# A change to a kernel

A Trainium2 kernel in Tile. Each change is traced through the code before it is run; then its result is given, and at the end why.

## The inputs

From the reference program:

~~~python
D_MODEL = 2048
BATCH = 1
SEQ = 256
DEPTH = 1
DEC_BATCH = 8
DEC_SEQ = 1
PAST_LEN = 2048
PAGE_SIZE = 128
MIX_WIDTH = D_MODEL
HEAD_DIM = 64
ATTN_WIDTH = MIX_WIDTH // 2
N_HEADS = ATTN_WIDTH // HEAD_DIM
N_KV_HEADS = max(1, N_HEADS // 8)
GRP = N_HEADS // N_KV_HEADS
WINDOW = 128
SSM_WIDTH = MIX_WIDTH - ATTN_WIDTH
SSM_CH_GROUP = 16
SSM_GROUPS = SSM_WIDTH // SSM_CH_GROUP
SSM_STATE = 64
D_FF = -(-8 * D_MODEL // (3 * 256)) * 256
PLE_DIM = 256
Q_WIDTH = N_HEADS * HEAD_DIM
KV_WIDTH = N_KV_HEADS * HEAD_DIM
IN_WIDTH = Q_WIDTH + 2 * KV_WIDTH + SSM_WIDTH
NORM_EPS = 1e-6
NEG_INF = -1e30
kernel_name = 'hymba_swa_sink_s5_decoder_step'
~~~

The reference program's inputs, by name, type and shape:

~~~text
x_prompt: float32 [1, 256, 2048]
x_sample: float32 [8, 1, 2048]
cache_k: float32 [1, 8, 128, 2, 64]
cache_v: float32 [1, 8, 128, 2, 64]
state_ssm_re: float32 [1, 8, 64, 64]
state_ssm_im: float32 [1, 8, 64, 64]
p_prompt: float32 [1, 1, 256, 256]
p_sample: float32 [1, 8, 1, 256]
g_pre_mix: float32 [1, 2048]
w_in: float32 [1, 2048, 2304]
attn_sinks: float32 [1, 16]
ssm_a_re: float32 [1, 64, 64]
ssm_a_im: float32 [1, 64, 64]
ssm_log_dt: float32 [1, 64]
ssm_b_re: float32 [1, 64, 64, 16]
ssm_b_im: float32 [1, 64, 64, 16]
ssm_c_re: float32 [1, 64, 16, 64]
ssm_c_im: float32 [1, 64, 16, 64]
ssm_d: float32 [1, 64, 16]
ssm_w_glu: float32 [1, 64, 16, 32]
g_attn_out: float32 [1, 1024]
g_ssm_out: float32 [1, 1024]
w_out: float32 [1, 2048, 2048]
g_post_mix: float32 [1, 2048]
g_pre_ffn: float32 [1, 2048]
w_gate_up: float32 [1, 2048, 11264]
w_down: float32 [1, 5632, 2048]
g_post_ffn: float32 [1, 2048]
w_ple_gate: float32 [1, 2048, 2048]
w_ple_proj: float32 [1, 256, 2048]
~~~

## The kernel

This version passes the check below. Parts that the changes do not touch are left out, as marked.

~~~python
import math
from contextlib import ExitStack
import numpy as np
import concourse.bass as bass
import concourse.tile as tile
from concourse import mybir
F32 = mybir.dt.float32
F32R = mybir.dt.float32r
I32 = mybir.dt.int32
ACTF = mybir.ActivationFunctionType
ALU = mybir.AluOpType
AX = mybir.AxisListType
P = 128
D = 2048
KD = D // P
T = 264
NP_ = 256
ND = 8
HD = 64
NH = 16
GRP = 8
DFF = 5632
KF = DFF // P
NGL = 32
EPS = 1e-6
LOOK = 2
NRAW = 4
NT2 = 1
NWARM = 14
NNAT = 6
PRIO = {"at": 2, "w": 3, "y": 3, "glu": 2, "x": 1, "g": 1, "set": 0, "xs": 3, "epi": 0, "nx": -1}
LEAD = [-1, 0.4, 8, 8]
ACC0, ACCU = 3, 10
RES = {"acc": ACC0, "bk": 8 - ACC0, "ws": 1, "yt": 1, "wt": 1, "X": 1, "sc": 1, "xt": 1, "ht": 1, "q": 2, "ut": 1, "ptt": 1, "sqa": 1, "gl": 1,
       "glu": 1, "sqo": 2, "io": 5, "gs": 2, "yo": 2, "sq": 2, "nrm": 1, "so": 2, "raw": NRAW, "wh": LOOK + 2, "wl": LOOK + 1}
def stream_plan():
    b = []
    def chunks(name, ms, nk):
        for m in ms:
            b.extend((name, m, k) for k in range(nk))
    def together(name, ms, nk):
        for k in range(nk):
            b.extend((name, m, k) for m in ms)
    together("in", [0, 4], 16)
    chunks("in", [1, 5, 2, 6, 3, 7, 8, 9] + list(range(10, 18)), 16)
    chunks("oa", range(16), 8)
    chunks("os", range(16), 8)
    chunks("pp", range(8), 2)
    together("gu", EARLY["gu"], 16)
    chunks("gu", [m for f in range(3, KF) for m in (f, KF + f) if m not in EARLY["gu"]], 16)
    chunks("dn", range(16), KF)
    chunks("pp", range(8, 16), 2)
    together("pg", EARLY["pg"], 16)
    chunks("pg", [m for m in range(16) if m not in EARLY["pg"]], 16)
    return [b[i:i + 8] for i in range(0, len(b), 8)]
EARLY = {"gu": (0, KF, 1, KF + 1, 2, KF + 2), "pg": (0, 1, 2, 3, 4, 5)}
UNITS = stream_plan()
NUNITS = len(UNITS)
NK = {"in": 16, "oa": 8, "os": 8, "pp": 2, "gu": 16, "dn": 44, "pg": 16}
class Pace:
    LAT = {"pe": 0.25, "dve": 0.22, "act": 0.24, "pool": 0.3, "sp": 0.0}
    def __init__(self):
        self.t = {"pe": 0.0, "dve": 0.0, "act": 0.0, "pool": 0.0, "sp": 0.0}
        self.link = 0.0
        self.table = None
        self.ev = {}
        self.tasks = []
        self.res = {n: [0.0] * c for n, c in RES.items()}
        self.cur = "pe"
    def use(self, eng, us):
        self.t[eng] += us
    def move(self, nbytes):
        self.t["sp"] += 0.5
        self.link = max(self.link, self.t["sp"] + 0.65) + nbytes / 350e3
    def sig(self, name, eng):
        self.ev[name] = self.link + 1.3 if eng == "sp" else self.t[eng] + self.LAT[eng]
    def rel(self, name, n=1):
        t = self.link + 1.3 if self.cur == "sp" else self.t[self.cur] + self.LAT[self.cur]
        self.res[name] = sorted(self.res[name] + [t] * n)
    def add(self, gen, ready=0.0, prio=5):
        task = {"g": gen, "ready": ready, "prio": prio, "n": len(self.tasks)}
        if self._advance(task):
            self.tasks.append(task)
    def _advance(self, task):
        try:
            r = next(task["g"])
        except StopIteration:
            return False
        eng, evs = r if isinstance(r, tuple) else (r, ())
        evs = [evs] if isinstance(evs, str) else list(evs)
        task["eng"], task["evs"] = eng, [e for e in evs if e[0] != "+"]
        task["res"] = [(n, int(c or 1)) for n, _, c in (e[1:].partition(":") for e in evs if e[0] == "+")]
        return True
    def run(self):
        while self.tasks:
            best = {}
            for task in self.tasks:
                if any(e not in self.ev for e in task["evs"]) or any(len(self.res[n]) < c for n, c in task["res"]):
                    continue
                eng = task["eng"]
                start = max([self.t[eng], task["ready"]] + [self.ev[e] for e in task["evs"]]
                            + [self.res[n][c - 1] for n, c in task["res"]])
                prio = task["prio"]
                key = (start, prio() if callable(prio) else prio)
                if eng not in best or key < best[eng][0]:
                    best[eng] = (key, task)
            if not best:
                raise RuntimeError("nothing can go on: " + str([(t["g"].__name__, t["eng"], t["evs"], t["res"]) for t in self.tasks]) + str(self.res))
            (start, _), task = min(best.values(), key=lambda b: b[0])
            eng = task["eng"]
            self.t[eng] = start
            for n, c in task["res"]:
                del self.res[n][:c]
            self.cur = eng
            more = self._advance(task)
            if more and task["eng"] == eng:
                task["ready"] = self.t[eng] + (0.13 if eng == "dve" else 0.0)
            else:
                task["ready"] = self.link + 1.3 if eng == "sp" else self.t[eng] + self.LAT[eng]
            if not more:
                self.tasks.remove(task)
def places(ap):
    i = np.array([ap.offset])
    for stride, n in ap.ap[1:]:
        i = (i[:, None] + stride * np.arange(n)[None]).reshape(-1)
    return i
def interleave(ops, issue=0.1, latency=0.13):
    writer, readers, deps = {}, {}, []
    for n, (_, args) in enumerate(ops):
        aps = [x for x in args if hasattr(x, "tensor")]
        d = set()
        for k, ap in enumerate(aps):
            t = ap.tensor.name
            w = writer.setdefault(t, np.full(2048, -1))
            i = places(ap)
            d.update(w[i].tolist())
            if k == 0:
                for m, j in readers.get(t, []):
                    if np.intersect1d(i, j).size:
                        d.add(m)
        for k, ap in enumerate(aps):
            if k:
                readers.setdefault(ap.tensor.name, []).append((n, places(ap)))
        writer[aps[0].tensor.name][places(aps[0])] = n
        deps.append(d - {-1, n})
    tail = [0.0] * len(ops)
    for n in reversed(range(len(ops))):
        for m in deps[n]:
            tail[m] = max(tail[m], tail[n] + issue + latency)
    order, end, t = [], {}, 0.0
    left = set(range(len(ops)))
    while left:
        ready = [(max([t] + [end[m] + latency for m in deps[n]]), -tail[n], n) for n in left if deps[n] <= end.keys()]
        t, _, n = min(ready)
        t += issue
        end[n] = t
        left.remove(n)
        order.append(ops[n][0])
    return order
def build(nc, tc, ctx, a):
    pace = Pace()
    V, S, G, PE, SP = nc.vector, nc.scalar, nc.gpsimd, nc.tensor, nc.sync
    def size(ap):
        n = 1
        for x in ap.shape[1:]:
            n *= x
        return n
    later = []
    def deferred(f):
        def g(*args):
            if later:
                later[-1].append((lambda: f(*args), args))
            else:
                f(*args)
        return g
    @deferred
    def tt(out, in0, in1, op):
        pace.use("dve", 0.065 + 1.042e-3 * size(out))
        V.tensor_tensor(out=out, in0=in0, in1=in1, op=op)
    def mul(out, in0, in1):
        tt(out, in0, in1, ALU.mult)
    def add(out, in0, in1):
        tt(out, in0, in1, ALU.add)
    def sub(out, in0, in1):
        tt(out, in0, in1, ALU.subtract)
    @deferred
    def stt(out, in0, scalar, in1, op0, op1):
        pace.use("dve", 0.07 + 1.042e-3 * size(out))
        V.scalar_tensor_tensor(out=out, in0=in0, scalar=scalar, in1=in1, op0=op0, op1=op1)
    @deferred
    def ts(out, in0, s1, op0, s2=None, op1=None):
        pace.use("dve", 0.07 + 1.042e-3 * size(out))
        if op1 is None:
            V.tensor_scalar(out=out, in0=in0, scalar1=s1, scalar2=None, op0=op0)
        else:
            V.tensor_scalar(out=out, in0=in0, scalar1=s1, scalar2=s2, op0=op0, op1=op1)
    @deferred
    def copy(out, in_):
        pace.use("dve", 0.065 + 0.52e-3 * size(out))
        V.tensor_copy(out=out, in_=in_)
    @deferred
    def recip(out, in_):
        pace.use("dve", 0.1)
        V.reciprocal(out=out, in_=in_)
    @deferred
    def fill(out, v):
        pace.use("dve", 0.1)
        V.memset(out, v)
    def pcopy(out, in_, scale=None):
        pace.use("pool", 0.1 + 1.0e-3 * size(out))
        if scale is None:
            G.tensor_copy(out=out, in_=in_)
        else:
            G.tensor_scalar(out=out, in0=in_, scalar1=scale, scalar2=None, op0=ALU.mult)
    def padd(out, in0, in1, op=ALU.add):
        pace.use("pool", 0.1 + 2.1e-3 * size(out))
        G.tensor_tensor(out=out, in0=in0, in1=in1, op=op)
    def act(out, in_, func=ACTF.Copy, **kw):
        own = {ACTF.Exp: 1, ACTF.Tanh: 1, ACTF.Gelu_apprx_tanh: 2, ACTF.Sigmoid: 3, ACTF.Silu: 4,
               ACTF.Abs_reciprocal_sqrt: 5}.get(func)
        if own and own != pace.table and not (func == ACTF.Tanh and pace.table in (1, 2, 3, 4)):
            pace.table = own
            pace.use("act", 1.28)
        pace.use("act", 0.07 + 0.833e-3 * size(out))
        S.activation(out=out, in_=in_, func=func, **kw)
    def mm(out, lhsT, rhs, cost, start=True, stop=True):
        pace.use("pe", cost)
        PE.matmul(out, lhsT, rhs, start=start, stop=stop)
    def tr(out, in_, ident):
        pace.use("pe", 0.11)
        PE.transpose(out, in_, ident)
    def dma(out, in_):
        n = 4.0
        for x in out.shape:
            n *= x
        pace.move(n)
        SP.dma_start(out=out, in_=in_)
    def r32(ap):
        return ap.bitcast(F32)
    const = ctx.enter_context(tc.tile_pool(name="const", bufs=1))
    big = ctx.enter_context(tc.tile_pool(name="big", bufs=1))
    raw_p = ctx.enter_context(tc.tile_pool(name="raw", bufs=NRAW))
    wh_p = ctx.enter_context(tc.tile_pool(name="wh", bufs=LOOK + 2))
    wl_p = ctx.enter_context(tc.tile_pool(name="wl", bufs=LOOK + 1))
    dram = ctx.enter_context(tc.tile_pool(name="dram", bufs=1, space=bass.MemoryType.DRAM))
    banks = ctx.enter_context(tc.tile_pool(name="banks", bufs=8, space=bass.MemoryType.PSUM))
    sm = ctx.enter_context(tc.tile_pool(name="sm", bufs=1))
    p1 = ExitStack()
    ph1 = p1.enter_context(tc.tile_pool(name="ph1", bufs=1))
    MID = {}
    def mid(shape, dt, tag, name, bufs=1):
        return MID["p"].tile(shape, dt, tag=tag, bufs=bufs, name=name)
    def bank(shape, name):
        return banks.tile(shape, F32, tag="bank", name=name)
    gains = const.tile([P, 80], F32, name="gains")
    hgss = const.tile([P, 8], F32, name="hgss")
    ident = const.tile([P, P], F32, name="ident")
    onesd = const.tile([P, P], F32, name="onesd")
    onesh = const.tile([P, P], F32, name="onesh")
    epst = const.tile([P, 1], F32, name="epst")
    spare = const.tile([P, 1], F32, name="spare")
    gpm, gat, gss = gains[:, 0:16], gains[:, 16:24], gains[:, 24:32]
    gpo, gpf, gff = gains[:, 32:48], gains[:, 48:64], gains[:, 64:80]
    raws, highs, lows = {}, {}, {}
    at = {"unit": 0}
    def w_load():
        for i in range(NUNITS):
            yield "sp", "+raw"
            raws[i] = raw_p.tile([P, 1024], F32, tag="raw", name="raw")
            if i == 0:
                for k in range(2):
                    dma(raws[i][:, 512 * k:512 * k + 512], a["w"][i][:, 512 * k:512 * k + 512])
                    pace.sig(f"raw0{k}", "sp")
                    if k == 0:
                        dma(sprm, a["sp"])
                        pace.sig("c_sp", "sp")
            else:
                dma(raws[i], a["w"][i])
            pace.ev[f"iss{i}"] = pace.t["sp"]
            pace.sig(f"raw{i}", "sp")
    def w_high():
        for i in range(NNAT, NUNITS):
            at["hi"] = i
            yield "act", [f"raw{i}", "+wh"]
            highs[i] = wh_p.tile([P, 1024], F32R, tag="wh", name="wh")
            act(highs[i], raws[i])
            pace.sig(f"wh{i}", "act")
    def w_low():
        for i in range(NNAT, NUNITS):
            at["lo"] = i
            yield "dve", [f"wh{i}", "+wl"]
            lows[i] = wl_p.tile([P, 1024], F32R, tag="wl", name="wl")
            sub(lows[i], raws.pop(i), r32(highs[i]))
            pace.rel("raw")
            pace.sig(f"wl{i}", "dve")
    def warm(func):
        act(spare, epst, func)
    def rstd(ssqs, ones, out, name, evs=()):
        yield "pe", ["+bk", "+nrm"]
        ps = bank([P, T], "ps_" + name)
        if len(ssqs) > 1:
            mm(ps, ones, ssqs[0], 0.45, stop=False)
            yield "pe", list(evs)
        mm(ps, ones, ssqs[-1]() if callable(ssqs[-1]) else ssqs[-1], 0.45, start=len(ssqs) == 1)
        yield "act"
        y0 = sm.tile([P, T], F32, tag="n_y0", name="n_y0")
        act(y0, ps, ACTF.Abs_reciprocal_sqrt, bias=epst)
        yield "dve"
        t1 = sm.tile([P, T], F32, tag="n_t1", name="n_t1")
        stt(t1, y0, -0.5, y0, ALU.mult, ALU.mult)
        stt(t1, ps, EPS, t1, ALU.add, ALU.mult)
        pace.rel("bk")
        stt(out, t1, 1.5, y0, ALU.add, ALU.mult)
        pace.rel("nrm")
    ops = {}
    XF = {}
    AH = {}
    R = {"in": ph1.tile([P, T], F32, tag="Rin", name="Rin")}
    R.update({n: sm.tile([P, T], F32, tag="R" + n, name="R" + n) for n in ("a", "s")})
    def prep_x():
        xt = big.tile([P, KD, T], F32, tag="X3", name="xt")
        XF["t"] = xt
        xr = big.tile([P, KD, T], F32, tag="X1", name="xr")
        XF["r"] = xr
        cuts = [0, 2, 4, 7, 10, 13, 16]
        for c, (k0, k1) in enumerate(zip(cuts, cuts[1:])):
            yield "sp", [f"iss{c - 1}"] if 0 < c < NRAW else []
            dma(xr[:, k0:k1, :], a["x"][:, k0:k1, :])
            pace.sig(f"xl{k0}", "sp")
            if c == 0:
                dma(gains, a["gains"])
                pace.sig("c_g", "sp")
            for k in range(k0, k1):
                pace.ev[f"xl{k}"] = pace.ev[f"xl{k0}"]
    def gain_x():
        for k in range(KD):
            yield "act", [f"xl{k}", "c_g"]
            if k == 0:
                ts(hgss, gss, 0.5, ALU.mult)
            act(XF["t"][:, k, :], XF["r"][:, k, :], scale=gpm[:, k:k + 1])
            pace.sig(f"x{k}", "act")
    def norm_x():
        ssq = ph1.tile([P, T], F32, tag="so", bufs=2, name="ssq_x")
        for k in range(KD):
            yield "act", [f"xl{k}", f"x{min(k, 1)}", "+sq"]
            xk = XF["r"][:, k, :]
            if k == 0:
                act(ssq, xk, ACTF.Square)
                pace.rel("sq")
            else:
                sq = ph1.tile([P, T], F32, tag="sq", bufs=2, name="sqx")
                act(sq, xk, ACTF.Square)
                yield "dve"
                add(ssq, ssq, sq)
                pace.rel("sq")
            pace.sig(f"xq{k}", "dve")
        yield from rstd([ssq], onesd, R["in"], "x")
        pace.sig("Rin", "dve")
    def split_x():
        yield "act", ["x15", "xq15"]
        xt = XF["t"]
        xa = big.tile([P, KD, T], F32R, tag="X1", name="xh")
        xb = big.tile([P, KD, T], F32R, tag="X2", name="xl")
        ops["in"] = (lambda k: xa[:, k, :], lambda k: xb[:, k, :])
        for k in range(KD):
            yield "act"
            act(xa[:, k, :], xt[:, k, :])
            yield "dve"
            sub(xb[:, k, :], xt[:, k, :], r32(xa[:, k, :]))
            pace.sig(f"xs{k}", "dve")
    def attn_start():
        yield "dve", ["xs15", "nat"]
        ah = big.tile([P, 16, T], F32R, tag="X3", name="aops")
        AH["t"] = ah
        ops["oa"] = (lambda k: ah[:, k, :], lambda k: ah[:, 8 + k, :])
        pace.sig("ah", "dve")
    def prep_p():
        yield "sp"
        pt = mid([P, 2, T], F32, "pt", "pt")
        dma(pt, a["p"])
        yield "act"
        pp = mid([P, 4, T], F32R, "ppo", "ppo")
        act(pp[:, 0:2, :], pt)
        yield "dve"
        sub(pp[:, 2:4, :], pt, r32(pp[:, 0:2, :]))
        ops["pp"] = (lambda k: pp[:, k, :], lambda k: pp[:, 2 + k, :])
        pace.sig("op_pp", "dve")
    kz = ph1.tile([P, 2, 256], F32, name="kz")
    vnat = ph1.tile([P, 2, P], F32, name="vnat")
    vself = ph1.tile([ND, P], F32, name="vself")
    ktd = ph1.tile([P, ND, 129], F32, name="ktd")
    vcd = ph1.tile([P, ND, P], F32, name="vcd")
    q32 = ph1.tile([P, ND, 32], F32, name="q32")
    dist = ph1.tile([P, 256], F32, name="dist")
    dbias = ph1.tile([P, 129], F32, name="dbias")
    hsc = ph1.tile([P, 9], F32, name="hsc")
    sinks = ph1.tile([P, 8, 4], F32, name="sinks")
    sinkd = ph1.tile([P, 2], F32, name="sinkd")
    dmask = ph1.tile([P, 2, 8], F32, name="dmask")
    ssq_a = ph1.tile([P, T], F32, name="ssq_a")
    ssq_s = sm.tile([P, T], F32, name="ssq_s")
    slopes = [2.0 ** (-8.0 * (h + 1) / NH) for h in range(NH)]
    def epi_k(ps):
        yield "dve", "Rin"
        for h in range(2):
            r = slice(64 * h, 64 * h + 64)
            mul(kz[r, h, :], ps[r, 0:256], R["in"][r, 0:256])
        mul(ktd[:, :, 128], ps[:, 256:264], R["in"][:, 256:264])
        pace.rel("acc")
        pace.sig("k", "dve")
        yield "sp"
        for h in range(2):
            r = slice(64 * h, 64 * h + 64)
            dma(a["o_k"][r, :], kz[r, h, 128:256])
        dma(a["o_kd"], ktd[:, :, 1:129])
        pace.sig("k_out", "sp")
    def epi_v(ps):
        yield "dve", "+q"
        vt = ph1.tile([P, T], F32, tag="q", bufs=2, name="vt")
        mul(vt, ps, R["in"])
        pace.rel("acc")
        yield "pe", "+bk"
        pv = bank([P, 3, P], "ps_v")
        for b in range(2):
            tr(pv[:, b, :], vt[:, 128 * b:128 * b + 128], ident)
        tr(pv[0:ND, 2, :], vt[:, 256:264], ident)
        pace.rel("q")
        yield "act"
        act(vnat, pv[:, 0:2, :])
        act(vself, pv[0:ND, 2, :])
        pace.rel("bk")
        pace.sig("v", "act")
        yield "sp"
        dma(a["o_v"], vnat[:, 1, :])
        ovd = a["o_vd"].rearrange("n r d -> r n d")
        dma(ovd[0:112], vcd[1:113, :, :])
        dma(ovd[112:127], vcd[113:128, :, :])
        dma(a["o_vd"][:, 127, :], vself)
        pace.sig("v_out", "sp")
    qt = {}
    def epi_q(ps, g):
        yield "dve", "+q"
        q = ph1.tile([P, T], F32, tag="q", bufs=2, name="q")
        qt[g] = q
        stt(q, ps, hsc[:, g:g + 1], R["in"], ALU.mult, ALU.mult)
        pace.rel("acc")
        yield "pool"
        for h in range(2):
            r = slice(64 * h, 64 * h + 64)
            pace.use("pool", 0.1)
            G.tensor_copy(out=q32[r, :, 8 * h + g], in_=q[r, 256:264])
        pace.sig(f"qd{g}", "pool")
        pace.sig(f"q{g}", "pool")
    def attn(g):
        yield "pe", [f"q{g}", "k", "v", "c_at"] + ([f"sfree{g - 1}"] if g else []) + ["+bk:2"]
        q = qt.pop(g)
        s0 = bank([P, 2, 128], "s0")
        s1 = bank([P, 2, 256], "s1")
        mm(s0, q[:, 0:128], kz[:, :, 0:128], 0.44)
        mm(s1, q[:, 128:256], kz[:, :, :], 0.86)
        pace.rel("q")
        yield "dve"
        s = ph1.tile([P, 768], F32, tag="s", bufs=1, name="s")
        mx = ph1.tile([P, 4], F32, tag="mx", bufs=2, name="mx")
        nm = ph1.tile([P, 4], F32, tag="nm", bufs=2, name="nm")
        es = ph1.tile([P, 4], F32, tag="es", bufs=2, name="es")
        den = ph1.tile([P, 4], F32, tag="den", bufs=2, name="den")
        for i, (dst, src, dd) in enumerate((
                (s[:, 0:128], s0[:, 0, :], dist[:, 128:256]), (s[:, 128:256], s0[:, 1, :], dist[:, 128:256]),
                (s[:, 256:512], s1[:, 0, :], dist), (s[:, 512:768], s1[:, 1, :], dist))):
            pace.use("dve", 0.13 + 1.042e-3 * size(dst))
            V.tensor_tensor_reduce(out=dst, in0=src, in1=dd, scale=-slopes[(i % 2) * GRP + g],
                                   scalar=sinks[:, g, i:i + 1], op0=ALU.add, op1=ALU.max, accum_out=mx[:, i:i + 1])
        pace.rel("bk", 2)
        ts(nm, mx, -1.0, ALU.mult)
        sub(es, sinks[:, g, :], mx)
        yield "act"
        act(es, es, ACTF.Exp)
        offs = [(0, 128), (128, 256), (256, 512), (512, 768)]
        for i, (b, e) in enumerate(offs):
            act(s[:, b:e], s[:, b:e], ACTF.Exp, bias=nm[:, i:i + 1], accum_out=den[:, i:i + 1])
        yield "dve"
        add(den, den, es)
        pace.use("dve", 0.1)
        V.reciprocal(out=den, in_=den)
        yield "act"
        for i, (b, e) in enumerate(offs):
            act(s[:, b:e], s[:, b:e], scale=den[:, i:i + 1])
        yield "pe", "+bk:2"
        pts = []
        for h in range(2):
            pt = bank([P, 3, P], "pt")
            tr(pt[:, 0, :], s[:, 128 * h:128 * h + 128], ident)
            for b in range(2):
                o = 256 + 256 * h + 128 * b
                tr(pt[:, 1 + b, :], s[:, o:o + 128], ident)
            pts.append(pt)
        pace.sig(f"sfree{g}", "pe")
        yield "act", "+ptt"
        ptt = ph1.tile([P, 2, 3, P], F32, tag="ptt", bufs=1, name="ptt")
        for h in range(2):
            act(ptt[:, h], pts[h])
        pace.rel("bk", 2)
        yield "pe", "+bk"
        o = bank([P, 256], "o")
        for h in range(2):
            r = slice(64 * h, 64 * h + 64)
            mm(o[r, :], vnat[:, 0, r], ptt[:, h, 0:2, :], 0.24, stop=False)
        for h in range(2):
            r = slice(64 * h, 64 * h + 64)
            mm(o[r, 128:256], vnat[:, 1, r], ptt[:, h, 2, :], 0.14, start=False)
        pace.rel("ptt")
        yield "act", ["+sqa", "ah"]
        ah = AH["t"]
        sq = ph1.tile([P, 256], F32, tag="sqa", bufs=1, name="sqa")
        act(ah[:, g, 0:256], o, scale=gat[:, g:g + 1])
        act(sq, o, ACTF.Square)
        yield "dve"
        stt(ah[:, 8 + g, 0:256], o, gat[:, g:g + 1], r32(ah[:, g, 0:256]), ALU.mult, ALU.subtract)
        pace.rel("bk")
        pace.rel("sqa")
        if g == 0:
            pace.use("dve", 0.2)
            V.tensor_copy(out=ssq_a[:, 0:256], in_=sq)
        else:
            add(ssq_a[:, 0:256], ssq_a[:, 0:256], sq)
        pace.sig(f"at{g}", "dve")
    def attn_dec():
        yield "pe", [f"qd{g}" for g in range(8)] + ["k", "v", "c_at", "+bk:2"]
        sd = [bank([P, 129], f"sd{i}") for i in range(2)]
        for n in range(ND):
            c = 32 * (n % 4)
            PE.matmul(sd[n // 4][c:c + 32, :], q32[:, n, :], ktd[:, n, :], start=True, stop=True, tile_position=(0, c))
            pace.use("pe", 0.13)
        yield "dve"
        s = ph1.tile([P, 2, 129], F32, name="sdec")
        for i in range(2):
            stt(s[:, i, :], sd[i], hsc[:, 8:9], dbias, ALU.mult, ALU.add)
        pace.rel("bk", 2)
        m4 = ph1.tile([P, 2], F32, name="md")
        nm = ph1.tile([P, 2], F32, name="nmd")
        es = ph1.tile([P, 2], F32, name="esd")
        den = ph1.tile([P, 2], F32, name="dend")
        pace.use("dve", 0.35)
        V.tensor_reduce(out=m4, in_=s, axis=AX.X, op=ALU.max)
        tt(m4, m4, sinkd, ALU.max)
        ts(nm, m4, -1.0, ALU.mult)
        sub(es, sinkd, m4)
        yield "act"
        act(es, es, ACTF.Exp)
        for i in range(2):
            act(s[:, i, :], s[:, i, :], ACTF.Exp, bias=nm[:, i:i + 1], accum_out=den[:, i:i + 1])
        yield "dve"
        add(den, den, es)
        pace.use("dve", 0.1)
        V.reciprocal(out=den, in_=den)
        pself = ph1.tile([P, 2, 8], F32, name="pself")
        for i in range(2):
            ts(s[:, i, :], s[:, i, :], den[:, i:i + 1], ALU.mult)
            ts(pself[:, i, :], dmask[:, i, :], s[:, i, 128:129], ALU.mult)
        yield "pe", "+bk"
        pt = bank([P, 4, P], "ptd")
        for i in range(2):
            tr(pt[:, i, :], s[:, i, 0:128], ident)
            tr(pt[0:ND, 2 + i, :], pself[:, i, :], ident)
        yield "act"
        ptd = ph1.tile([P, 2, P], F32, tag="ptd", name="ptd")
        psd = ph1.tile([ND, 2, P], F32, name="psd")
        act(ptd, pt[:, 0:2, :])
        act(psd, pt[0:ND, 2:4, :])
        pace.rel("bk")
        yield "pe", "+bk:2"
        od = [bank([P, P], f"od{i}") for i in range(2)]
        for i in range(2):
            mm(od[i], psd[:, i, :], vself, 0.9, stop=False)
        for n in range(ND):
            c = 32 * (n % 4)
            PE.matmul(od[n // 4][c:c + 32, :], ptd[:, n // 4, c:c + 32], vcd[:, n, :], start=False, stop=True, tile_position=(0, c))
            pace.use("pe", 0.13)
        yield "act"
        ods = ph1.tile([P, 2, P], F32, tag="ptd", name="ods")
        for i in range(2):
            act(ods[:, i, :], od[i])
        pace.rel("bk", 2)
        yield "pe", "+bk"
        ot = bank([P, 2, P], "otd")
        for i in range(2):
            tr(ot[:, i, :], ods[:, i, :], ident)
        yield "act"
        dec = ph1.tile([P, 8, 8], F32, name="decT")
        for h in range(2):
            r = slice(64 * h, 64 * h + 64)
            for i in range(2):
                act(dec[r, :, 4 * i:4 * i + 4],
                    ot[r, i, :].rearrange("p (n c) -> p c n", n=4)[:, 8 * h:8 * h + 8, :])
        pace.rel("bk")
        yield "dve"
        sqd = ph1.tile([P, 8, 8], F32, name="sqd")
        mul(sqd, dec, dec)
        pace.use("dve", 0.15)
        V.tensor_reduce(out=ssq_a[:, 256:264], in_=sqd.rearrange("p g n -> p n g"), axis=AX.X, op=ALU.add)
        mul(dec, dec, gat.unsqueeze(2).to_broadcast([P, 8, 8]))
        yield "act"
        ah = AH["t"]
        act(ah[:, 0:8, 256:264], dec)
        yield "dve"
        sub(ah[:, 8:16, 256:264], dec, r32(ah[:, 0:8, 256:264]))
        pace.sig("atd", "dve")
    def attn_norm():
        yield "pe", ["atd"] + [f"at{g}" for g in range(8)]
        pace.sig("op_oa", "pe")
        yield from rstd([ssq_a], onesh, R["a"], "a")
        pace.sig("Ra", "dve")
    sprm = ph1.tile([P, 3, NGL], F32, name="sprm")
    fw_re = ph1.tile([P, 8, NGL], F32, name="fw_re")
    al_re = ph1.tile([P, 8, NGL], F32, name="al_re")
    fw2 = ph1.tile([P, 2, 8, NGL], F32, name="fw2")
    al2 = ph1.tile([P, 2, 8, NGL], F32, name="al2")
    fw_im, al_im = fw2[:, 1], al2[:, 1]
    ct = ph1.tile([P, NGL, 32], F32, name="ct")
    st2 = ph1.tile([P, 2, NGL, 32], F32, name="st2")
    st = st2[:, 0]
    rho8 = ph1.tile([P, NGL], F32, name="rho8")
    as0 = ph1.tile([P, 2, NGL, ND], F32, name="as0")
    s0t = ph1.tile([P, 2, NGL, ND], F32, name="s0t")
    fst = ph1.tile([P, 2, NGL], F32, name="fst")
    T2 = [ph1.tile([P, 8, P], F32, name=f"T{i}") for i in range(NT2)]
    U2 = [ph1.tile([P, 8, 64], F32, name=f"U{i}") for i in range(2)]
    SB2 = [ph1.tile([P, 2, 4, P], F32, name=f"SB{i}") for i in range(1)]
    us = [dram.tile([8, 16, 8, 64], F32, name=f"us{e}") for e in range(8)]
    ut = ph1.tile([P, 8, 64], F32, name="ut")
    ys = [dram.tile([8, 16, 8, 2, 64], F32, name=f"ys{q}") for q in range(4)]
    td = [dram.tile([240, P], F32, name=f"td{i}") for i in range(2)]
    ppd = dram.tile([16, P, T], F32, name="ppd")
    x1d = dram.tile([P, KD, T], F32, name="x1d")
    smalls = {}
    rt1, rt2, rsh, rho = [ph1.tile([P, 2, 4, 32], F32, name=n) for n in ("rt1", "rt2", "rsh", "rho")]
    def small(name, dt=F32):
        if name not in smalls:
            smalls[name] = ph1.tile([P, NGL], dt, name="z_" + name)
        return smalls[name]
    def exp_poly(out, x):
# ... lines 643 to 656 left out
    def cmul(ore, oim, are, aim, bre, bim, t):
        mul(t[0], are, bre)
        mul(t[1], aim, bim)
        mul(t[2], are, bim)
        mul(t[3], aim, bre)
        sub(ore, t[0], t[1])
        add(oim, t[2], t[3])
    def ssm_setup():
# ... lines 665 to 724 left out
        def scr():
            return [SC.rearrange("p a b c -> p (a b c)")[:, n:n + 8 * NGL].rearrange("p (a g) -> p a g", a=8)
                    for n in (0, 8 * NGL)] + [x.rearrange("p a g k -> p (a g k)").rearrange("p (a g) -> p a g", a=8)
                                              for x in (rt1, rt2)]
        def bc(x, n):
            return x.unsqueeze(1).to_broadcast([P, n, NGL])
# ... lines 731 to 746 left out
        stt(fw_im, fw_re, -1.0, fw_im, ALU.mult, ALU.subtract)
        parts = [("tab", ["c_sp"], list(steps))]
        steps.clear()
        RT = [x.rearrange("p a g k -> p (a g k)").rearrange("p (a g) -> p a g", a=8) for x in (rt1, rt2, rsh, rho)]
        def scr():
            return RT
# ... lines 753 to 772 left out
        while n < 32:
# ... lines 774 to 783 left out
            if n < 32:
# ... lines 785 to 790 left out
                pc, psn = npc, nps
        parts.append(("rot", [], list(steps)))
        steps.clear()
        w = [x.rearrange("p a g -> p (a g)").rearrange("p (g n) -> p g n", n=ND) for x in scr()]
# ... lines 795 to 807 left out
    def minus():
        yield "act"
        act(st2[:, 1], st, scale=-1.0)
        pace.sig("rot2", "act")
    def gsl(e):
        return slice(4 * e, 4 * e + 4)
    XT, HG = {}, {}
    def view_j(tab, e):
        return tab[:, :, gsl(e)].rearrange("p j g -> p g j").unsqueeze(3).to_broadcast([P, 4, 8, 16])
    SC = ph1.tile([P, 4, 8, 16], F32, name="sc")
    def outer(o, tre, tab, b, bs, e):
        mul(SC, view_j(tre, e), bs.unsqueeze(2).to_broadcast([P, 4, 8, 16]))
        for ri in range(2):
            yield "dve"
            mul(o[:, ri], view_j(tab[:, ri], e), b[:, 1 - ri].unsqueeze(2).to_broadcast([P, 4, 8, 16]))
        yield "dve"
        o, t = o.rearrange("p r g j c -> p r (g j c)"), SC.rearrange("p g j c -> p (g j c)")
        add(o, o, t.unsqueeze(1).to_broadcast([P, 2, 512]))
        pace.rel("sc")
    def ssm_x(e):
        yield "sp", ["+X", "+xt", "iss1"]
        xtab = ph1.tile([P, 512], F32, tag="xtab", name="xtab")
# ... lines 830 to 833 left out
        bs = ph1.tile([P, 4, 16], F32, tag="bs", name="bs")
# ... lines 835 to 838 left out
        X = ph1.tile([P, 2, 4, 8, 16], F32, tag="X", name="X")
# ... lines 840 to 853 left out
        xt = ph1.tile([P, 4, 2, 2, 64], F32, tag="XT", bufs=1, name="XT")
        XT[e] = xt
        ht = ph1.tile([P, P], F32, tag="ht", name="ht")
# ... lines 857 to 866 left out
        t7 = ph1.tile([P, P], F32, tag="t7", name="t7")
# ... lines 868 to 876 left out
    def ssm_g(e):
        yield "sp", [f"G{e - 1}"] if e else ["iss1"]
        c = ph1.tile([P, 2, 4, 16], F32, tag="cm", name="cm")
        dma(c, a["cm"][e])
        cs = ph1.tile([P, 4, 16], F32, tag="cs", name="cs")
        yield "pool"
        padd(cs, c[:, 0], c[:, 1], ALU.subtract)
        yield "dve", ["tab", "+sc"] + ([f"Y{e - 1}"] if e > 0 else [])
        g_ = ph1.tile([P, 2, 4, 8, 16], F32, tag="G", name="G")
        HG[e] = g_
        yield from outer(g_, fw_re, fw2, c, cs, e)
        pace.sig(f"G{e}", "dve")
    def ssm_w(e):
# ... lines 890 to 904 left out
        ws = ph1.tile([P, 4, P], F32, tag="ws", bufs=1, name="ws")
# ... lines 906 to 913 left out
        wt = ph1.tile([P, 2, 4, 41], F32, tag="wt", name="wt")
# ... lines 915 to 930 left out
        SB = SB2[0]
# ... lines 932 to 946 left out
    def ssm_side(e):
# ... lines 948 to 954 left out
        SB = SB2[0]
# ... lines 956 to 959 left out
    def ssm_y(e):
# ... lines 961 to 965 left out
        py = bank([P, 4, P], "py")
# ... lines 967 to 976 left out
        gy = ph1.tile([P, 4, P], F32, tag="ws", bufs=1, name="gy")
# ... lines 978 to 985 left out
        yt = ph1.tile([P, 4, P], F32, tag="yt", name="yt")
# ... lines 987 to 992 left out
    def ssm_glu(c, first):
        yield "sp", [f"ys{c % 4}0", f"ys{c % 4}1", "+gl", "+glu"]
        gt = ph1.tile([P, T], F32, tag="gt", bufs=1, name="gt")
        wg = ph1.tile([P, 2, P], F32, tag="wg", bufs=1, name="wg")
# ... lines 997 to 1007 left out
        sg = ph1.tile([P, T], F32, tag="sg", name="sg")
        act(sg, zb, ACTF.Tanh, scale=0.5)
        yield "dve"
        s = ph1.tile([P, T], F32, tag="so", bufs=2, name="so")
# ... lines 1012 to 1018 left out
        sq = ph1.tile([P, T], F32, tag="sq", bufs=2, name="sqs")
# ... lines 1020 to 1030 left out
    def ssm_norm():
        yield "pe", [f"sop{c}" for c in range(8)]
        pace.sig("op_os", "pe")
        yield from rstd([ssq_s], onesh, R["s"], "s")
        pace.sig("Rs", "dve")
    def ssm_out():
        yield "sp", [f"fst{e}" for e in range(8)]
        dma(a["o_st"], fst)
        yield "sp", [f"sd{e}" for e in range(8)]
        dma(a["o_sd"], as0)
        pace.sig("ssm_out", "sp")
    def epi_u(ps, c):
        yield "dve", ["+ut", "Rin", "c_zero"]
        pm = "p (k j) -> p j k"
        mul(ut[:, :, 0:32], ps[:, 0:256].rearrange(pm, j=8), R["in"][:, 0:256].rearrange(pm, j=8))
        mul(ut[:, 7, 33:41], ps[:, 256:264], R["in"][:, 256:264])
        mul(ut[:, 0, 41:49], ps[:, 256:264], R["in"][:, 256:264])
        pace.rel("acc")
        yield "sp"
        dma(us[c].rearrange("j c g k -> (c g) j k"), ut)
        pace.rel("ut")
        pace.sig(f"us{c}", "sp")
    X2 = {}
    def epi_oa(ps, m):
        yield "dve", "Ra"
        mul(X2["o"][:, m, :], ps, R["a"])
        pace.rel("acc")
        pace.sig(f"oa{m}", "dve")
# ... lines 1059 to 1104 left out
        def square(k):
            yield "act"
            act(sq[:, k, :], o[:, k, :], ACTF.Square)
            pace.sig(f"sf{k}", "act")
# ... lines 1109 to 1128 left out
    def epi_pp(ps, m):
        yield "act", "+io"
        t = mid([P, T], F32, "io", "ppt", 5)
        act(t, ps)
        pace.rel("acc")
        yield "sp"
        dma(ppd[m], t)
        pace.rel("io")
        pace.sig(f"pp{m}", "sp")
    gps = {}
    def fpart(f):
        if f < 8:
            t = X2["f0"]
            return t[:, f, :], t[:, 8 + f, :]
        t = X2["f1"]
        return t[:, 0, f - 8, :], t[:, 1, f - 8, :]
# ... lines 1145 to 1190 left out
    def ffn_end():
        yield "sp", ["x1d"]
        x1 = big.tile([P, KD, T], F32, tag="X3", name="x1")
# ... lines 1194 to 1197 left out
        X2["x2h"] = big.tile([P, KD, T], F32R, tag="X2", name="x2h")
# ... lines 1199 to 1203 left out
        def part(k):
            yield "dve"
            stt(o2[:, k, :], o2[:, k, :], gff[:, k:k + 1], R["o"], ALU.mult, ALU.mult)
            yield "dve"
            add(o2[:, k, :], o2[:, k, :], x1[:, k, :])
            yield "act"
            act(xh[:, k, :], o2[:, k, :])
            if k == 0:
                pace.sig("pg_first", "act")
            yield "dve"
            sub(xl[:, k, :], o2[:, k, :], r32(xh[:, k, :]))
            pace.sig(f"x2_{k}", "dve")
# ... lines 1216 to 1218 left out
    def fetch_pp(m):
        yield "sp", [f"pp{m}", "+io"]
        pps[m] = mid([P, T], F32, "io", "ppr", 5)
        dma(pps[m], ppd[m])
        pace.sig(f"ppr{m}", "sp")
# ... lines 1224 to 1241 left out
    EPI = {
# ... lines 1243 to 1260 left out
    with ExitStack() as order:
# ... lines 1262 to 1296 left out
        def enter(name):
            if name == "oa":
                X2["o"] = big.tile([P, KD, T], F32, tag="X2", name="oo")
                ops["sop"] = big.tile([P, 16, T], F32R, tag="X1", name="sops")
# ... lines 1301 to 1303 left out
            if name == "os":
                order.enter_context(tc.manual_schedule())
                p1.close()
                MID["p"] = ctx.enter_context(tc.tile_pool(name="mid", bufs=1))
                X2["xs"] = mid([P, 2, KD, T], F32, "f1", "xs")
                pace.add(prep_p(), prio=3)
                X2["hl"] = big.tile([P, KD, T], F32R, tag="X3", name="hl")
# ... lines 1311 to 1317 left out
            if name == "dn":
                X2["o2"] = big.tile([P, KD, T], F32, tag="X1", name="o2")
# ... lines 1320 to 1323 left out
        def mix_start():
            yield "dve", ["os14"]
            X2["hh"] = big.tile([P, KD, T], F32R, tag="X1", name="hh")
            pace.add(mix_end(), prio=0)
        def x_again():
            yield "sp"
            for k in (0, 8):
                dma(X2["xs"][:, 0, k:k + 8, :], a["x"][:, k:k + 8, :])
            pace.sig("x_again", "sp")
        def ffn_start():
            yield "dve", ["x1d"]
            X2["f0"] = big.tile([P, 16, T], F32R, tag="X2", name="f0")
            pace.sig("f_at", "dve")
            yield "dve", ["Rf"]
            X2["f1"] = mid([P, 2, KF - 8, T], F32R, "f1", "f1")
            pace.sig("f1_at", "dve")
        def need_op(name, k):
            if name == "in":
                return f"xs{k}"
            if name in ("oa", "os", "pp"):
                return "op_" + name
            if name == "gu":
                return f"h{k}"
            if name == "dn":
                return f"f{k}"
            return f"x2_{k}"
# ... lines 1350 to 1440 left out
    def cols(v):
        return np.ascontiguousarray(np.asarray(v).reshape(-1, P).T)
# ... lines 1443 to 1467 left out
    def st(v):
        v = np.asarray(v)
        return v.reshape((2, NGL, 64) + v.shape[2:])
# ... lines 1471 to 1475 left out
    def eighths(v):
        return v.reshape(P, 2, 8, 4, -1).transpose(2, 0, 1, 3, 4).reshape(8, P, -1)
# ... lines 1478 to 1507 left out
_OUTS = {
# ... lines 1509 to 1511 left out
def kernel(**inputs):
# ... lines 1513 to 1517 left out
    for n, v in arrays.items():
        a[n] = nc.dram_tensor("in_" + n, v.shape, F32, kind="ExternalInput").ap()
    for n, shape in _OUTS.items():
        a[n] = nc.dram_tensor(n, shape, F32, kind="ExternalOutput").ap()
# ... lines 1522 to 1535 left out
~~~

## The check

Each version is built for the chip and then run in the instruction-level simulator with its race detector on. The run must end, and the outputs must be finite and agree with the reference within bounds. A version can fail by a data race, a semaphore race, a deadlock, NaN or inf, wrong values, a read of memory that it has not written, or a refusal by the build. The simulator fills memory that was never written with NaN and refuses most reads of bytes that still belong to an earlier tile. Tile gives a tile its slot at its first write; tiles of one tag take their slots in the order in which the code first writes them, while other ready work may be reordered; a deadlock over slots is found when the kernel is built.

## Change 1, to the kernel above

~~~diff
--- before.py
+++ after.py
@@ -41,8 +41,8 @@
     def together(name, ms, nk):
         for k in range(nk):
             b.extend((name, m, k) for m in ms)
-    together("in", [0, 4], 16)
-    chunks("in", [1, 5, 2, 6, 3, 7, 8, 9] + list(range(10, 18)), 16)
+    together("in", [8, 9], 16)
+    chunks("in", [10, 11, 12, 13, 14, 15, 16, 17, 0, 4, 1, 5, 2, 6, 3, 7], 16)
     chunks("oa", range(16), 8)
     chunks("os", range(16), 8)
     chunks("pp", range(8), 2)
@@ -415,7 +415,7 @@
         dma(a["o_kd"], ktd[:, :, 1:129])
         pace.sig("k_out", "sp")
     def epi_v(ps):
-        yield "dve", "+q"
+        yield "dve", ["Rin", "+q"]
         vt = ph1.tile([P, T], F32, tag="q", bufs=2, name="vt")
         mul(vt, ps, R["in"])
         pace.rel("acc")
@@ -439,7 +439,7 @@
         pace.sig("v_out", "sp")
     qt = {}
     def epi_q(ps, g):
-        yield "dve", "+q"
+        yield "dve", ["Rin", "+q"]
         q = ph1.tile([P, T], F32, tag="q", bufs=2, name="q")
         qt[g] = q
         stt(q, ps, hsc[:, g:g + 1], R["in"], ALU.mult, ALU.mult)
~~~

### Trace

1. The diff, hunk by hunk.
- Hunk 1: `stream_plan` reorders the "in" blocks. Chunks 8 and 9 now go first, interleaved over k, then 10..17, then 0, 4, 1, 5, 2, 6, 3, 7. It touches `UNITS`, the order of the epilogues, and the model resources "acc", "q", "ut".
- Hunk 2: `epi_v` also waits for the event "Rin" before it takes "+q" and reads `R["in"]`.
- Hunk 3: `epi_q` gets the same wait.

2. Unit count. Before and after there are 2 + 16 = 18 chunks of 16 blocks, 288 blocks, 36 units. The new list holds each of 0..17 once. `NUNITS` and all shapes stay the same, and no tile is added.

3. Which chunk is which. `IN_WIDTH` = 1024 + 256 + 1024 = 2304 = 18 × 128. `epi_q(ps, g)` has 8 values of g and `epi_u(ps, c)` has 8 values of c. The natural map is 0..7 q, 8 k, 9 v, 10..17 u. The old order 0, 4, 1, 5, 2, 6, 3, 7 does not fit that: `attn` waits for "k" and "v" before `pace.rel("q")`, "q" has 2 slots, and each `epi_q` holds one until `attn(g)`. With q0, q4 first, a third q epilogue would block holding "acc", and `epi_v` would need "+q" as well. Two q slots held by q0 and q4, with `epi_v` needing one and `attn` needing "v", is a cycle, so the passing kernel cannot use the natural map.

4. A map that fits the passing order. The order 0, 4, 1, 5, 2, 6, 3, 7 matches `ys{c % 4}0`, `ys{c % 4}1` in `ssm_glu`: eighths paired as q and q + 4. `epi_u` and `epi_k` already wait for "Rin", while `epi_v` and `epi_q` did not, which fits u first, then k, then v and q. So 0..7 are u, 8 is k, 9 is v, 10..17 are q. `EPI`, `stream` and `_layout` are left out, so this map is inferred from the printed waits only. Under it the change puts k and v first, q next, u last.

5. Is `R["in"]` read before it is written? `norm_x` signals "Rin" after `rstd` emits its last `stt(out, ...)`. `epi_k` has `yield "dve", "Rin"`; hunks 2 and 3 give the other two the same wait. All three reads are therefore traced after the write, and Tile orders them with semaphores.

6. Tag "q", first trips. `epi_v` takes one slot and returns it after the transposes. q for g = 0 and g = 1 take both. `attn(0)` needs "q0", "k", "v", "c_at", "+bk:2", and releases "q" right after its two score matmuls. `attn(1)` needs "sfree0", signalled before `attn(0)` reaches "ah". So q2 and q3 get slots.

7. Does "ah" close a cycle? `attn(0)` holds one bank (`o`) at `yield "act", ["+sqa", "ah"]`, and `attn_start` waits for "xs15" and "nat". "xs15" needs `split_x` only: "x15" and "xq15". The first `NNAT` = 6 units skip the high/low split: units 0..3 carry chunks 8 and 9, units 4..5 carry chunk 10, now q0. The signal of "nat" is left out; the name and `ah` reusing tag "X3" of `xt` tie it to the end of these units. Chunk 10 needs the third of `ACC0` = 3 accumulators and no epilogue, so those six units finish without any attention step.

8. Banks while "ah" is late. "bk" has 8 − 3 = 5. `attn(0)` holds 1, having released "ptt". `attn(1)` takes 2 and returns them, takes 2 for `pt`, returns them, then holds 1. `attn(2)` repeats this with 3 free. None of this blocks the "nat" units, which use "acc". With SSM work waiting for `us{c}`, demand for "bk" early is lower.

9. Middle and last trips. Chunk 13 (q3) waits for a q slot, holding "acc", until `attn(1)` has issued; the stream stalls and resumes. The "sfree" chain runs g = 0..7 in stream order. `attn_dec` waits for all `qd{g}` and for "atd"-independent events; it reads `AH["t"]` with no "ah" wait. By then chunks 11..17 have used split units, which wait for `xs{k}`, and `attn(5)` has started. The key exists.

10. The u chunks keep their relative order, so `ut`, `us[c]`, `HG`, `XT` and the `G{e-1}`/`Y{e-1}` chains meet the same sequence, later. `enter("oa")` now follows u7 directly; it declares tiles, and "X1"/"X2" are freed by the last "in" matmul. `epi_v` reads `vcd` and `epi_k` writes `ktd` earlier: their loads are in the left-out constants code, and `ident` likewise; "Rin" already comes after a full pass over x.

11. Weighing. No printed line gives a certain fault. The riskiest moved access is the early read of `R["in"]` in `epi_v` and `epi_q`, closed by the new "Rin" waits. A possible fault remains: `dma(ovd[0:112], vcd[1:113, :, :])` traced before a late load of `vcd`, or weights packed in a fixed order; neither can be shown from the printed lines. The version is expected to pass.

Verdict before the run: it passes the check (chance of passing: 62 in 100).

### Result

The version passed the check.

## Why change 1 passed

A near version read memory that it had not written, or went out of bounds:

~~~text
RuntimeError: Attempt to read data for sbuf tensor Rin_88 (id: 13) accessed memory that's uninitialized
~~~

From that version to this one:

~~~diff
--- before.py
+++ after.py
@@ -416,5 +416,5 @@
         pace.sig("k_out", "sp")
     def epi_v(ps):
-        yield "dve", "+q"
+        yield "dve", ["Rin", "+q"]
         vt = ph1.tile([P, T], F32, tag="q", bufs=2, name="vt")
         mul(vt, ps, R["in"])
@@ -440,5 +440,5 @@
     qt = {}
     def epi_q(ps, g):
-        yield "dve", "+q"
+        yield "dve", ["Rin", "+q"]
         q = ph1.tile([P, T], F32, tag="q", bufs=2, name="q")
         qt[g] = q
~~~

The reorder moves chunks 8 and 9 to the front of the "in" stream, and with them epilogues that read `R["in"]`. Its only printed writer is the last instruction of `rstd`, `stt(out, t1, 1.5, y0, ALU.add, ALU.mult)`, after which `norm_x` signals "Rin".

The deciding rule comes from the code. `Pace.run` fixes the order in which instructions are traced, and a task starts only when its listed events exist. Tile makes a read wait for writes traced before it, not for a later one.

`yield "dve", ["Rin", "+q"]` puts `mul(vt, ps, R["in"])` in `epi_v` and the `stt` in `epi_q` after that write. The near version has `yield "dve", "+q"` in both places and stops on an uninitialized read of `Rin_88`. The message does not name the instruction. It is likely the `mul` in `epi_v`: chunk 9, likely v, now ends in unit 3, and only "+q" holds it back.

The original kernel has the same bare yields. The first eight chunks there are likely u, whose `epi_u` waits for "Rin" before `pace.rel("acc")`. With 3 accumulators, later chunks could not start before the write. That map rests on the left-out `EPI`. On the chip (not run) nothing would make such a read wait for the later write.

The trace in hindsight. Step 5 decided it, and the near version's message confirms that risk. Step 9 says that by then "`attn(5)` has started", which a recount bears out. The last of the `qd{g}` events needs a "q" slot for q7. With 2 slots and `epi_v` using one first, that takes seven releases, from `epi_v` and `attn(0)` to `attn(5)`. So `attn(5)` had passed its score matmuls, and that part of the step holds.

Steps 4, 7, 9 and 10 rested on left-out lines: the chunk map, the signal of "nat", and the loads of `vcd`, `ktd` and `ident`. The pass settles both doubts of step 11 for the simulator: `vcd` was loaded in time and the weight packing follows `UNITS`.

To carry over. When the stream order of chunks changes, list every tile that each epilogue now running earlier reads. Check that its own yield waits for the writer's event, since the old order may have supplied that wait only through a neighbour.
